# A change to a kernel

A Trainium2 kernel in raw Bass. Each change is traced through the code before it is run; then its result is given, and at the end why.

## The inputs

From the reference program:

~~~python
D_MODEL = 2048
BATCH = 1
SEQ = 512
DEPTH = 1
HEAD_DIM = 128
HEADS_PER_GROUP = 4
DILATED_GROUPS = ((128, 1), (512, 4), (2048, 16))
N_ATTN_HEADS = HEADS_PER_GROUP * len(DILATED_GROUPS)
ATTN_WIDTH = N_ATTN_HEADS * HEAD_DIM
ATTN_OUT_WIDTH = HEADS_PER_GROUP * HEAD_DIM
ATTN_BLOCK = 128
ROPE_THETA = 10000.0
CONV_CHANNELS = D_MODEL // 2
CONV_WIDTH = 31
N_BRANCHES = 2
IN_SPLITS = [ATTN_WIDTH, 2 * ATTN_WIDTH, 3 * ATTN_WIDTH, 3 * ATTN_WIDTH + 2 * CONV_CHANNELS]
IN_COLS = 3 * ATTN_WIDTH + 2 * CONV_CHANNELS + N_BRANCHES * D_MODEL
PEER_HEADS = 8
PEER_N_KEYS = 128
PEER_N_EXPERTS = PEER_N_KEYS * PEER_N_KEYS
PEER_QUERY_DIM = 256
PEER_HALF = PEER_QUERY_DIM // 2
PEER_TOPK = 16
PEER_CHUNK = 128
NORM_EPS = 1e-6
MASK_VALUE = -1e30
kernel_name = 'hybrid_dilated_conformer_peer_block'
_drawn_inputs = setup_inputs
def setup_inputs(seed: int = 0) -> dict:
    key = jax.random.key(seed)
    ks = jax.random.split(key, 20)
    f32 = jnp.float32
    D = D_MODEL
    nrm = lambda k, shape, scale: jax.random.normal(k, shape, f32) * scale
    return {
        'x': nrm(ks[0], (BATCH, SEQ, D), 1.0),
        'c': nrm(ks[1], (BATCH, D), 1.0),
        'positions': (jnp.arange(SEQ, dtype=jnp.int32)[None, :]
                      + jax.random.randint(ks[2], (BATCH, 1), 0, 4096, dtype=jnp.int32)),
        'ada_w': nrm(ks[3], (DEPTH, D, 6 * D), 0.5 * D ** -0.5),
        'ada_b': nrm(ks[4], (DEPTH, 6 * D), 0.01),
        'norm_gains': 1.0 + nrm(ks[5], (DEPTH, 4, D), 0.05),
        'w_in': nrm(ks[6], (DEPTH, D, IN_COLS), D ** -0.5),
        'w_attn_o': nrm(ks[7], (DEPTH, ATTN_OUT_WIDTH, D), ATTN_OUT_WIDTH ** -0.5),
        'conv_w': nrm(ks[8], (DEPTH, CONV_WIDTH, 1, CONV_CHANNELS), CONV_WIDTH ** -0.5),
        'conv_b': nrm(ks[9], (DEPTH, CONV_CHANNELS), 0.01),
        'conv_ln_g': 1.0 + nrm(ks[10], (DEPTH, CONV_CHANNELS), 0.05),
        'conv_ln_b': nrm(ks[11], (DEPTH, CONV_CHANNELS), 0.01),
        'w_conv_o': nrm(ks[12], (DEPTH, CONV_CHANNELS, D), CONV_CHANNELS ** -0.5),
        'w_out': nrm(ks[13], (DEPTH, D, D), D ** -0.5),
        'peer_w_q': nrm(ks[14], (DEPTH, D, PEER_HEADS * PEER_QUERY_DIM), D ** -0.5),
        'peer_sub_keys': nrm(ks[15], (DEPTH, PEER_HEADS, 2, PEER_N_KEYS, PEER_HALF), PEER_HALF ** -0.5),
        'peer_down': nrm(ks[16], (DEPTH, PEER_N_EXPERTS, D), D ** -0.5),
        'peer_up': nrm(ks[17], (DEPTH, PEER_N_EXPERTS, D), (PEER_HEADS * PEER_TOPK) ** -0.5),
    }
def setup_inputs(seed=0):
    import zlib
    import numpy as np
    out = dict(_drawn_inputs(seed))
    spreads = {}
    factors = {'conv_ln_b': 3.607}
    for name, (base, spread) in spreads.items():
        noise = np.random.default_rng([zlib.crc32(name.encode()), seed]).standard_normal(out[name].shape)
        drawn = base * np.exp(spread * noise) if base else spread * noise
        out[name] = __import__('jax').numpy.asarray(drawn.astype(out[name].dtype))
    for name, factor in factors.items():
        out[name] = (out[name] * factor).astype(out[name].dtype)
    return out
~~~

## The kernel

This version passes the check below. Parts that the changes do not touch are left out, as marked.

~~~python
import concourse.bass as bass
from concourse import mybir
from contextlib import ExitStack
import itertools
D = 2048
S = 512
P = 128
DH = 128
HG = 4
NG = 3
DILATIONS = (1, 4, 16)
AW = NG * HG * DH
CC = D // 2
CW = 31
CO = CC // P
PH = 8
TK = 16
KT = D // P
TT = S // P
NT = 512
EPS = 1e-6
SCALE = float(DH) ** -0.5
MASK = -1e30
# ... lines 24 to 35 stand in the diff
    return (p, 0, 128) if p < 128 + DRAIN else (p - DRAIN, 128, BLOCKS)
C_ID = 0
C_ONE = C_ID + P
C_SEL = C_ONE + P
# ... lines 40 to 48 left out
S_ADAB = S_C + KT
S_GAIN = S_ADAB + 6 * KT
S_CB = S_GAIN + 4 * KT
# ... lines 52 to 56 left out
PI = 3.1415925
PI_C1 = 6.28125
PI_C2 = 0.0019350051879882812
PI_C3 = TWO_PI - PI_C1 - PI_C2
# ... lines 61 to 74 stand in the diff
                v += 4
            else:
                a += 4
    return done, act, dve
# ... lines 79 to 99 stand in the diff
    for b in range(count):
        s = b % few if b < change else (b - change) % more
        table.append((s, fills.get(s, 0), last.get(s)))
        fills[s] = fills.get(s, 0) + 1
        last[s] = b
    return table
D_KB, U_KB = (64, 72, 80, 0, 8), (88, 96, 104, 16, 169)
# ... lines 107 to 113 stand in the diff
        on_dve |= {(5 + 3 * g, 2), (5 + 3 * g, 3), (6 + 3 * g, 0), (6 + 3 * g, 1), (6 + 3 * g, 2)}
    count, n = {}, [0, 0]
    for chunk in itertools.product(range(13), range(4)):
        n[chunk in on_dve] += 1
        count[chunk] = n[chunk in on_dve]
    return on_dve, count
# ... lines 120 to 132 left out
def block_kernel(nc, x, ada_w, w_in, w_attn_o, w_conv_o, w_out, w_q, down, up, keysT, pos, small, const, out):
# ... lines 134 to 141 left out
    with ctx:
# ... lines 143 to 149 left out
        ps = psum[:, :].rearrange("p (b n) -> p b n", b=8)
# ... lines 151 to 186 left out
        cv = u[:, :, 0:S]
# ... lines 188 to 193 left out
        attnT = view(161, HG, S)
# ... lines 195 to 213 left out
        ident = cst[:, C_ID:C_ID + P]
        ones = cst[:, C_ONE:C_ONE + P]
# ... lines 216 to 225 left out
        tring = [view(kb, 4, NT) for kb in T_KB]
        x_row = [view(kb, D) for kb in T_KB]
        hT = view(32, KT, S)
        mixT = view(112, KT, S)
# ... lines 230 to 232 left out
        sqt = view(185, HG, S - P)
        keys = [view(104, KT, P), view(169, KT, P)]
        sc = [view(kb, KT, P) for kb in (169, 144, 152, 160)]
# ... lines 236 to 262 left out
        scr_o = nc.dram_tensor("attn_parts", [NG, S, OW], fp32, kind="Internal").ap()
# ... lines 264 to 274 left out
        w_in_sem = [sem(f"w_in{s}") for s in range(4)]
# ... lines 276 to 319 left out
        t_in = [sem(f"t_in{s}") for s in range(len(T_KB))]
        t_used = sem("t_used")
        g_done = sem("g_done")
        act_took = sem("act_took")
        dve_took = sem("dve_took")
        mix_ready = sem("mix_ready")
        adaT_done = sem("adaT_done")
        modc_ready = sem("modc_ready")
        sqs_used = sem("sqs_used")
        sq2_ready = sem("sq2_ready")
        ss_done = sem("ss_done")
        std2_ready = sem("std2_ready")
        h2n_ready = sem("h2n_ready")
        h2_ready = sem("h2_ready")
        keys_in = sem("keys_in")
        gap2_ready = sem("gap2_ready")
        exp2_ready = sem("exp2_ready")
        routed = sem("routed")
# ... lines 338 to 359 left out
        def _(sp):
            def ada_load(q):
                for i in range(4):
                    for j in range(2):
                        n = 8 * q + 2 * i + j
                        if n >= 4:
                            sp.wait_ge(ada_used, n - 3)
# ... lines 367 to 372 left out
            def early_load(G, half):
                phase = EARLY.index(G)
                j, q = phase // 2, 2 * (phase % 2) + half
                for i in range(4):
                    n = 8 * phase + 4 * half + i
                    if n >= 4:
                        sp.wait_ge(early_used, n - 3)
                    nc.sync.dma_start(early_ada[phase][i], ada_w[i * NT:(i + 1) * NT, (2 + j) * D + q * NT:(2 + j) * D + (q + 1) * NT]
                                      .rearrange("(k p) c -> p k c", p=P)).then_inc(early_in[i], 16)
            def w_load(c0, G):
                for s in range(4):
                    if G - 1 in EARLY and s == 0:
                        if G - 1 == EARLY[1]:
                            sp.wait_ge(glu_ready, 8)
                        if G - 1 > EARLY[1]:
                            heads = HG * ((G - 5) // 3)
                            sp.wait_ge(pv_done, heads)
                            sp.wait_ge(z_ready, heads)
                        early_load(G - 1, 0)
                    if s < 3:
                        sp.wait_ge(w_used, 3 * (G - 1) + s + 1)
                    else:
                        sp.wait_ge(proj_done, 4 * G)
# ... lines 396 to 402 left out
            w_load(GLU0 + CC + NT, 2)
            w_load(GLU0 + NT, 3)
            for g in range(NG):
                for part in range(3):
                    w_load(g * NT + part * AW, 4 + 3 * g + part)
            at = 0
            def put(dst, src):
                nonlocal at
                s, _, prev = T_SLOT[at]
                if prev is not None:
                    whole, value = ENDS[prev]
                    sp.wait_ge(g_done if whole else t_used, value)
                nc.sync.dma_start(dst[s], src).then_inc(t_in[s], 16)
                at += 1
            def rows(w, r0, n, c0):
                put([r[:, 0:n // P, :] for r in tring], w[r0:r0 + n, c0:c0 + NT].rearrange("(k p) c -> p k c", p=P))
            def stores(J):
                sp.wait_ge(out_ready, J + 1)
                r0 = 32 * J
# ... lines 422 to 464 stand in the diff
        @block.gpsimd
        def _(pool):
            def low(G, s):
# ... lines 468 to 480 left out
            for n in range(2 * KT):
                if n >= 4:
                    pool.wait_ge(ada2_used, n - 3)
                j, i = 2 + n // KT, n % KT
                nc.gpsimd.dma_start(ada_ring[n % 4], ada_w[i * P:(i + 1) * P, (2 + j) * D:(3 + j) * D]).then_inc(ada2_in[n % 4], 16)
# ... lines 486 to 491 left out
            pool.wait_ge(ada2_used, 2 * KT)
            for first, last in ((0, 128), (128, BLOCKS)):
                for i in range(first, last + UP_LAG):
                    if i < last:
                        s, _, prev = D_SLOT[i]
                        if i % 128 < 32 and i % 8 == 0:
                            pool.wait_ge(routed, 4 * (i // 128) + i % 128 // 8 + 1)
# ... lines 499 to 505 stand in the diff
                        s, _, prev = U_SLOT[b]
# ... lines 507 to 513 stand in the diff
            def mm(o, a, b, start, stop):
                return nc.tensor.matmul(o, a, b, start=start, stop=stop)
            pe.wait_ge(consts_in, 32)
            def transpose_x(k):
                if k >= 3:
                    pe.wait_ge(h_high, k - 2)
                for t in range(TT):
                    ins = nc.tensor.transpose(ps[:, k % 3, t * P:(t + 1) * P], xt[:, t, k * P:(k + 1) * P], ident)
                ins.then_inc(xT_done, 1)
            def columns(bank, at, sums, count):
                for k in range(count):
                    ins = mm(ps[:, bank, at + k:at + k + 1], sums[:, k * P:(k + 1) * P], ones[:, 0:1], True, True)
                return ins
            def product(o, a_high, a_low, b_high, b_low, start, stop):
                mm(o, a_high, b_high, start, False)
                mm(o, a_high, b_low, False, False)
                return mm(o, a_low, b_high, False, stop)
            def split_ready(G, s):
                pe.wait_ge(w_low_dve if (G, s) in LOW_ON_DVE else w_low_done, LOW_COUNT[G, s])
            def project_chunk(G, half, s):
                split_ready(G, s)
                for m in range(4):
                    cols = slice(m * P, (m + 1) * P)
# ... lines 537 to 589 left out
            for g, dil in enumerate(DILATIONS):
# ... lines 591 to 604 left out
                def scores(h):
                    H = HG * g + h
                    if h >= 2:
                        pe.wait_ge(s_read, H - 1)
                    S_ = psum[:, 1024 * (h % 2):1024 * (h % 2) + 1024].rearrange("p (b k) -> p b k", b=TT)
                    for b in range(TT):
                        qb = q_sb[:, h, b * P:(b + 1) * P]
                        if g == 0:
                            pb = max(b - 1, 0)
                            mm(S_[:, b, 0:P], qb, k_sb[:, h, pb * P:(pb + 1) * P], True, True)
                        ins = mm(S_[:, b, P:2 * P], qb, k_sb[:, h, b * P:(b + 1) * P], True, True)
                    ins.then_inc(s_done, 1)
# ... lines 617 to 666 left out
            def modulation_columns(j):
# ... lines 668 to 671 left out
                pe.wait_ge(ada2_used, KT * (j - 1))
                columns(7, KT * j, acc[j % 2], KT).then_inc(adaT_done, 1)
            def g3_rows():
                pe.wait_ge(modc_ready, 3)
                for kb in range(4):
                    for c in range(4):
                        ins = mm(ps[32 * c:32 * c + 32, 7, kb * P:(kb + 1) * P],
                                 modc[:, 3, 4 * c + kb:4 * c + kb + 1].to_broadcast([P, 32]), ident, True, True)
                ins.then_inc(g3_done, 1)
# ... lines 681 to 692 left out
            def weighted_rows(b):
                s, fills, _ = U_SLOT[b]
                J = b // 32
# ... lines 696 to 703 left out
            def z_sum(J):
                pe.wait_ge(zsq_ready, J + 1)
                pe.wait_ge(h2r_ready, 4 * (J + 1) if J in (3, GROUPS - 1) else 4 * (J + 2))
                mm(ps[:, 7, 0:1], same, zq[:, 0:1], True, True).then_inc(zss_done, 1)
            def x2_rows(J):
                pe.wait_ge(zstd_ready, J + 1)
                for kb in range(4):
                    for c in range(4):
                        ins = mm(ps[32 * c:32 * c + 32, 7, kb * P:(kb + 1) * P],
                                 mixT[:, 4 * c + kb, 32 * J:32 * J + 32], ident, True, True)
                ins.then_inc(x2r_done, 1)
            pos_ = 0
            def retrieve(upto):
                nonlocal pos_
                while pos_ < upto:
                    b, first, last = place(pos_)
                    if b % 32 == 0 and b < last:
                        for i in range(4):
                            h2_quarter(b // 32, i)
                    if first <= b - LAG < last:
                        weighted_rows(b - LAG)
                    J = b // 32 - 1
                    if first <= 32 * J < last and b % 32 == 25:
                        z_sum(J)
                    if first <= 32 * J < last and b % 32 == 27:
                        x2_rows(J)
                    pos_ += 1
            chunk_at = 0
            def chunk_in():
# ... lines 733 to 834 stand in the diff
            st = Steps(act, act_step)
            A = nc.scalar.activation
            nc.scalar.dma_start(sml, small).then_inc(consts_in, 16)
            nc.scalar.dma_start(cst, const).then_inc(consts_in, 16)
            nc.scalar.dma_start(cosT.bitcast(i32), pos[0:1, :].to_broadcast([P, S])).then_inc(pos_in, 16)
# ... lines 840 to 842 left out
            A(csil, sml[:, S_C:S_C + KT], ACT.Silu).then_inc(csil_ready, 1)
# ... lines 844 to 846 left out
            A(std[:, 0:TT], ssq[:, 0:TT], ACT.Sqrt, scale=1.0 / D, bias=eps).then_inc(std_ready, 1)
# ... lines 848 to 882 left out
            for g in range(NG):
# ... lines 884 to 918 left out
                for b in range(TT):
                    rows = scr_o[g, b * P:(b + 1) * P, :] if g == 0 else scr_o[g].rearrange("(l r) c -> r l c", r=TT)[b]
                    nc.scalar.dma_start(rows, o_sb[:, b, :]).then_inc(o_stored, 16)
# ... lines 922 to 934 left out
            for c in range(CO):
                act.wait_ge(ln_centred, c + 1)
                A(sq[:, c, :], cv[:, c, :], ACT.Square).then_inc(ln_sq, 1)
# ... lines 938 to 944 left out
            def attention_turned(t):
                act.wait_ge(attnT_done, t + 1)
                A(attnT[:, :, t * P:(t + 1) * P], ps[:, 4 + t % 2, :].rearrange("p (h d) -> p h d", h=HG), ACT.Copy).then_inc(attnT_ready, 1)
            def gate_exp(t, n):
                act.wait_ge(gap2_ready, 4 * t + n + 1)
                g_ = gate[:, 2 * n:2 * n + 2, :]
                A(g_, g_, ACT.Exp).then_inc(exp2_ready, 1)
            def h2_quarters(J):
                for i in range(4):
# ... lines 954 to 956 left out
                    A(h2r[:, i * NT:(i + 1) * NT], ps[:, 7, :], ACT.Copy).then_inc(h2r_ready, 1)
# ... lines 958 to 972 left out
            def z_std(J):
                act.wait_ge(zss_done, J + 1)
                A(zq[:, 1:2], ps[:, 7, 0:1], ACT.Sqrt, scale=1.0 / D, bias=eps).then_inc(zstd_ready, 1)
            pos_ = 0
            def retrieve(upto):
                nonlocal pos_
                while pos_ < upto:
                    b, first, last = place(pos_)
                    if b % 32 == 0 and b < last:
                        h2_quarters(b // 32)
                    unit = b // 16 - 1
                    if first <= 16 * unit < last:
                        if b % 16 == 3:
                            unit_gelu(unit)
                        if 7 <= b % 16 < 15:
                            block_weights(16 * unit + 2 * (b % 16 - 7))
                            block_weights(16 * unit + 2 * (b % 16 - 7) + 1)
                    J = b // 32 - 1
                    if first <= 32 * J < last and b % 32 == 24:
                        z_squares(J)
# ... lines 993 to 1057 stand in the diff
                            act.wait_ge(g_done, DONE[c, "sc", i - 1] + 4)
                        A(sqt[:, m, 0:n], ps[:, m, 0:n], ACT.Copy).then_inc(act_took, 1)
                    for m in range(4):
                        act.wait_ge(g_done, DONE[c, "sc", i] + m + 1)
# ... lines 1062 to 1076 stand in the diff
            st = Steps(dve, dve_step)
            V = nc.vector
            dve.wait_ge(consts_in, 32)
            dve.wait_ge(pos_in, 16)
# ... lines 1081 to 1131 left out
            def conv_pair(c0, lows, early=None):
                if c0:
                    dve.wait_ge(conv_ready, c0)
                last = {}
                for j in range(1, CW):
                    for c in (c0, c0 + 1):
                        total, tap, src = conv_sum[c - c0], sc_w[:, c, j:j + 1], u[:, c, j:j + S]
# ... lines 1139 to 1191 left out
            def rope(dst, g, h, bank, n):
                dve.wait_ge(proj_done, n)
                dil = DILATIONS[g]
                src = ps[:, bank, :]
# ... lines 1196 to 1241 left out
            for c in range(CO):
                V.scalar_tensor_tensor(cv[:, c, :], ps[:, 7, :], -1.0 / CC, cv[:, c, :], ALU.mult, ALU.add).then_inc(ln_centred, 1)
# ... lines 1244 to 1266 left out
            for c in range(CO):
                V.tensor_tensor(cv[:, c, :], cv[:, c, :], ln_r, ALU.mult).then_inc(ln_norm, 1)
# ... lines 1269 to 1324 left out
            def in_blocks(buf, t, j, s, n):
                at = 32 * j + 8 * n
                return buf[32 * s:32 * s + 32, t % 2, at:at + 8].rearrange("p (h q) -> p h q", h=2)
            def route(t, n, step):
# ... lines 1329 to 1355 left out
                else:
                    for j in range(4):
                        for s in range(4):
                            rows = picked[32 * j:32 * j + 32].rearrange("p h b (q s) -> p h b q s", s=4)
                            ins = V.scalar_tensor_tensor(in_blocks(idx4, t, j, s, n), rows[:, :, 0, :, s], float(P),
                                                         rows[:, :, 1, :, s], ALU.mult, ALU.add)
                    ins.then_inc(routed, 1)
            def gates(t, n):
                dve.wait_ge(exp2_ready, 4 * t + n + 1)
                g_ = gate[:, 2 * n:2 * n + 2, :]
                st.link(V.tensor_reduce(den, g_, AX, ALU.add))
                st.link(V.reciprocal(rden, den))
                for j in range(4):
                    for s in range(4):
                        rows = g_[32 * j:32 * j + 32].rearrange("p h (q s) -> p h q s", s=4)
                        ins = V.tensor_tensor(in_blocks(gate4, t, j, s, n), rows[:, :, :, s],
                                              rden[32 * j:32 * j + 32].unsqueeze(2).to_broadcast([32, 2, 4]), ALU.mult)
                ins.then_inc(gate_ready, 1)
            def dot(b):
                s, fills, _ = D_SLOT[b]
# ... lines 1376 to 1380 left out
            def unit_act(n):
# ... lines 1382 to 1385 left out
                at = 16 * (n % 8)
                V.tensor_tensor(actv[:, n % 2, :], gel[:, n % 2, :], gate4[:, n // 8 % 2, at:at + 16], ALU.mult).then_inc(act_ready, 1)
# ... lines 1388 to 1399 left out
            def retrieve(upto):
                nonlocal pos_
                while pos_ < upto:
                    b, first, last = place(pos_)
                    J = b // 32 - 1
                    if first <= 32 * J < last and b % 32 == 28:
                        finish(J)
                    if b < last:
                        dot(b)
                    unit = b // 16 - 1
# ... lines 1410 to 1416 stand in the diff
                        if step == 20:
# ... lines 1418 to 1442 stand in the diff
                        dve.wait_ge(act_took, ATOOK[c, "gc", cg] + m + 1)
                        dve.wait_ge(g_done, DONE[c, "co", cg] + m + 1)
                        V.tensor_tensor(sgc[:, m, 0:n], sgc[:, m, 0:n], ps[:, m, 0:n], ALU.mult).then_inc(dve_took, 1)
                    for m in range(4):
# ... lines 1447 to 1453 stand in the diff
                            modulation(0)
                            modulation(1)
                        if cg == 2:
# ... lines 1457 to 1464 stand in the diff
                    st.did(V.tensor_tensor(y_, y_, row[:, 0:n].unsqueeze(1).to_broadcast(wide), ALU.mult))
                st.seen(st.n)
                for t in range(n // P):
                    tokens_t = slice(t0 + t * P, t0 + (t + 1) * P)
                    for m in range(4):
                        dve.wait_ge(g_done, DONE[c, "x", t] + m + 1)
                        for k in range(4):
                            ins = V.scalar_tensor_tensor(mixT[:, 4 * m + k, tokens_t], hT[:, 4 * m + k, tokens_t],
# ... lines 1473 to 1495 stand in the diff
    import numpy as np
    c = np.zeros((P, C_END), np.float32)
    c[:, C_ID:C_ID + P] = np.eye(P)
# ... lines 1499 to 1515 left out
def kernel(x, c, positions, ada_w, ada_b, norm_gains, w_in, w_attn_o, conv_w, conv_b, conv_ln_g, conv_ln_b,
           w_conv_o, w_out, peer_w_q, peer_sub_keys, peer_down, peer_up):
# ... lines 1518 to 1526 left out
    keysT = np.asarray(peer_sub_keys).reshape(2 * PH, P, P).transpose(2, 0, 1).reshape(P, 2 * PH * P)
    ins = {
        "x": np.asarray(x)[0], "ada_w": np.asarray(ada_w)[0], "w_in": np.asarray(w_in)[0],
        "w_attn_o": np.asarray(w_attn_o)[0], "w_conv_o": np.asarray(w_conv_o)[0], "w_out": np.asarray(w_out)[0],
        "w_q": np.asarray(peer_w_q)[0], "down": np.asarray(peer_down)[0], "up": np.asarray(peer_up)[0],
        "keysT": keysT, "pos": np.asarray(positions), "small": small, "const": constants(),
    }
    nc = bacc.Bacc("TRN2", target_bir_lowering=False, num_devices=1)
    arrays, args = {}, []
    for name, a in ins.items():
        arrays[f"in_{name}"] = np.ascontiguousarray(a)
        args.append(nc.dram_tensor(f"in_{name}", a.shape, mybir.dt.from_np(a.dtype), kind="ExternalInput").ap())
# ... lines 1539 to 1542 left out
~~~

## The check

Each version is built for the chip and then run in the instruction-level simulator with its race detector on. The run must end, and the outputs must be finite and agree with the reference within bounds. A version can fail by a data race, a semaphore race, a deadlock, NaN or inf, wrong values, a read of memory that it has not written, or a refusal by the build. The simulator fills memory that was never written with NaN and refuses most reads of bytes that still belong to an earlier tile.

## Change 1, to the kernel above

~~~diff
--- before.py
+++ after.py
@@ -24,12 +24,14 @@
 LOWEST = -3.4028235e38
 GLU0 = 3 * AW
 GATE0 = GLU0 + 2 * CC
-TAIL = ((0, P), (P, S - P))
+STAGES = (("mix", 0, P), ("rest", 0, P), ("mix", P, S - P), ("rest", P, P), ("rest", 2 * P, S - 2 * P))
+NTH = [sum(k == kind for k, _, _ in STAGES[:c]) for c, (kind, _, _) in enumerate(STAGES)]
+FIRST = 2
 GROUPS = TT * 4
 BLOCKS = GROUPS * 32
 LAG = 24
 UP_LAG = 22
-WIDE = 160
+WIDE = 208
 DRAIN = 32
 END = BLOCKS + DRAIN + 64
 def place(p):
@@ -61,14 +63,17 @@
 ROUND = 12582912.0
 def mix_at(k):
     return 12 - 4 * (k // 4) + k % 4
+def tail_groups(c):
+    stage, t0, n = STAGES[c]
+    if stage == "mix":
+        return [(kind, cg, k) for cg in range(4) for kind, k in (("ga", 4), ("gc", 4), ("ao", 2), ("co", 2))]
+    return ([("out", i, 4) for i in range(4)] + [("x", t, 1) for t in range(n // P)]
+            + [(kind, i, k) for i in range(4) for kind, k in (("q", 4), ("sc", 0))])
 def tail_counts():
     done, act, dve = {}, {}, {}
     d = a = v = 0
-    for c, (t0, n) in enumerate(TAIL):
-        groups = [(kind, cg) for cg in range(4) for kind in ("ga", "gc", "ao", "co")]
-        groups += [("out", i) for i in range(4)] + [("x", t) for t in range(n // P)]
-        groups += [(kind, i) for i in range(4) for kind in ("q", "sc")]
-        for kind, i in groups:
+    for c in range(len(STAGES)):
+        for kind, i, _ in tail_groups(c):
             done[c, kind, i], act[c, kind, i], dve[c, kind, i] = d, a, v
             d += 4
             if kind in ("ao", "co", "x"):
@@ -79,21 +84,29 @@
 DONE, ATOOK, VTOOK = tail_counts()
 def chunk_ends():
     out, plain = [], 0
-    for c, (t0, n) in enumerate(TAIL):
-        groups = [(kind, cg, k) for cg in range(4) for kind, k in (("ga", 4), ("gc", 4), ("ao", 2), ("co", 2))]
-        groups += [("out", i, 4) for i in range(4)] + [("x", t, 1) for t in range(n // P)] + [("q", i, 4) for i in range(4)]
-        for kind, i, k in groups:
+    for c in range(len(STAGES)):
+        for kind, i, k in tail_groups(c):
             for _ in range(k - 1):
                 plain += 1
                 out.append((False, plain))
-            out.append((True, DONE[c, kind, i] + 4))
+            if k:
+                out.append((True, DONE[c, kind, i] + 4))
     return out
 ENDS = chunk_ends()
+LAST = len(STAGES) - 1
+TAIL_END = DONE[LAST, "sc", 3] + 4
 def tail_chunks(c):
-    return 4 * 12 + 16 + TAIL[c][1] // P + 16
+    return sum(k for _, _, k in tail_groups(c))
+ALONE = sum(tail_chunks(c) for c in range(FIRST))
 def block_pace():
-    last = 48 + 16 + TAIL[1][1] // P + 4
-    return [min((i + 1) * (128 + DRAIN) // last, 128 + DRAIN) for i in range(tail_chunks(1))]
+    out = [(i + 1) * 106 // 48 for i in range(48)]
+    out += [106 + (i + 1) * (128 + DRAIN - 106) // 17 for i in range(17)]
+    out += [128 + DRAIN + 8 * i for i in range(4) for _ in range(4)]
+    out += [128 + DRAIN + 24 + 3 * (i + 1) // 2 for i in range(tail_chunks(LAST))]
+    assert len(out) == len(ENDS) - ALONE
+    return out
+def reached(chunks):
+    return PACE[chunks - 1 - ALONE] if chunks > ALONE else 0
 PACE = block_pace()
 def slot_table(count, change, few, more):
     table, fills, last = [], {}, {}
@@ -107,7 +120,7 @@
 D_SLOT = slot_table(BLOCKS, WIDE, 3, len(D_KB))
 U_SLOT = slot_table(BLOCKS, WIDE, 3, len(U_KB))
 T_KB = (0, 8, 16, 24, 96)
-T_SLOT = slot_table(tail_chunks(0) + tail_chunks(1), tail_chunks(0), len(T_KB), 3)
+T_SLOT = slot_table(len(ENDS), ALONE, len(T_KB), 3)
 def low_counts():
     on_dve = {(2, 2), (2, 3), (3, 0), (3, 1)}
     for g in range(NG):
@@ -422,43 +435,43 @@
                 for c in range(4):
                     nc.sync.dma_start(out[r0:r0 + 32, c * NT:(c + 1) * NT], zs[32 * c:32 * c + 32, :]).then_inc(out_stored, 16)
             stored = 0
-            def behind(c):
+            def behind():
                 nonlocal stored
-                if c == 1:
-                    i = at - tail_chunks(0) - 7
-                    while i >= 0 and 32 * stored + 62 <= PACE[i]:
-                        stores(stored)
-                        stored += 1
+                while 32 * stored + 62 + (DRAIN if stored > 3 else 0) <= reached(at - 7):
+                    stores(stored)
+                    stored += 1
             sp.wait_ge(proj_done, 52)
             nc.sync.dma_start(keys[0].rearrange("p k c -> p (k c)"), keysT).then_inc(keys_in, 16)
-            for c, (t0, n) in enumerate(TAIL):
-                for cg in range(4):
-                    for s in range(4):
-                        rows(w_in, s * NT, NT, GATE0 + cg * NT)
-                        behind(c)
-                    for s in range(4):
-                        rows(w_in, s * NT, NT, GATE0 + D + cg * NT)
-                        behind(c)
-                    for s in range(2):
-                        rows(w_attn_o, s * 2 * P, 2 * P, cg * NT)
-                        behind(c)
-                    for s in range(2):
-                        rows(w_conv_o, s * NT, NT, cg * NT)
-                        behind(c)
-                if c == 1:
-                    sp.wait_ge(routed, 4)
-                    nc.sync.dma_start(keys[1].rearrange("p k c -> p (k c)"), keysT).then_inc(keys_in, 16)
-                for i in range(4):
-                    for s in range(4):
-                        rows(w_out, s * NT, NT, i * NT)
-                        behind(c)
-                for t in range(t0 // P, (t0 + n) // P):
-                    put(x_row, x[t * P:(t + 1) * P, :])
-                    behind(c)
-                for i in range(4):
-                    for s in range(4):
-                        rows(w_q, s * NT, NT, i * NT)
-                        behind(c)
+            for c, (kind, t0, n) in enumerate(STAGES):
+                if kind == "mix":
+                    for cg in range(4):
+                        for s in range(4):
+                            rows(w_in, s * NT, NT, GATE0 + cg * NT)
+                            behind()
+                        for s in range(4):
+                            rows(w_in, s * NT, NT, GATE0 + D + cg * NT)
+                            behind()
+                        for s in range(2):
+                            rows(w_attn_o, s * 2 * P, 2 * P, cg * NT)
+                            behind()
+                        for s in range(2):
+                            rows(w_conv_o, s * NT, NT, cg * NT)
+                            behind()
+                else:
+                    if NTH[c] == 1:
+                        sp.wait_ge(routed, 4)
+                        nc.sync.dma_start(keys[1].rearrange("p k c -> p (k c)"), keysT).then_inc(keys_in, 16)
+                    for i in range(4):
+                        for s in range(4):
+                            rows(w_out, s * NT, NT, i * NT)
+                            behind()
+                    for t in range(t0 // P, (t0 + n) // P):
+                        put(x_row, x[t * P:(t + 1) * P, :])
+                        behind()
+                    for i in range(4):
+                        for s in range(4):
+                            rows(w_q, s * NT, NT, i * NT)
+                            behind()
             for J in range(stored, GROUPS):
                 stores(J)
             sp.wait_ge(out_stored, 64 * GROUPS)
@@ -499,7 +512,7 @@
                         if prev is not None:
                             pool.wait_ge(dots_done, prev + 1)
                         if i == WIDE:
-                            pool.wait_ge(g_done, DONE[1, "sc", 3] + 4)
+                            pool.wait_ge(g_done, TAIL_END)
                         gather(down, d_row[s], i, d_in[s])
                     b = i - UP_LAG
                     if b >= first:
@@ -507,7 +520,7 @@
                         if prev is not None:
                             pool.wait_ge(u_used, prev + 1)
                         if b == WIDE:
-                            pool.wait_ge(g_done, DONE[1, "sc", 3] + 4)
+                            pool.wait_ge(g_done, TAIL_END)
                         gather(up, u_row[s], b, u_in[s])
         @block.tensor
         def _(pe):
@@ -733,102 +746,113 @@
                 s, fills, _ = T_SLOT[chunk_at]
                 pe.wait_ge(t_in[s], 16 * (fills + 1))
                 return s
-            def chunk_out(c):
+            def chunk_out():
                 nonlocal chunk_at
                 chunk_at += 1
-                if c == 1:
-                    retrieve(PACE[chunk_at - 1 - tail_chunks(0)])
-            def tail(c):
-                t0, n = TAIL[c]
-                tok = slice(t0, t0 + n)
-                def group(chunks, per, src, place, free, base, between=None):
-                    for s in range(chunks):
-                        r = tring[chunk_in()]
-                        for m in range(4):
-                            if s == 0 and free is not None:
-                                pe.wait_ge(free, base + m + 1)
-                            for k in range(per):
-                                ins = mm(ps[:, m, 0:n], r[:, k, m * P:(m + 1) * P], src[:, place(per * s + k), tok],
-                                         s == 0 and k == 0, s == chunks - 1 and k == per - 1)
-                            if s == chunks - 1:
-                                ins.then_inc(g_done, 1)
-                        if s < chunks - 1:
-                            ins.then_inc(t_used, 1)
-                        if s == 0 and between is not None:
-                            between()
-                        chunk_out(c)
-                def plain(k):
-                    return k
-                def squares(buf, count, first, last):
-                    for i in range(count):
-                        ins = mm(ps[:, 6, 0:n], ones, buf[:, i, 0:n], first and i == 0, last and i == count - 1)
-                    return ins
+                retrieve(reached(chunk_at))
+            def group(chunks, per, src, place, t0, n, free, base, between=None, behind=None):
+                for s in range(chunks):
+                    r = tring[chunk_in()]
+                    for m in range(4):
+                        if s == 0 and free is not None:
+                            pe.wait_ge(free, base + m + 1)
+                        for k in range(per):
+                            ins = mm(ps[:, m, 0:n], r[:, k, m * P:(m + 1) * P], src[:, place(per * s + k), t0:t0 + n],
+                                     s == 0 and k == 0, s == chunks - 1 and k == per - 1)
+                        if s == chunks - 1:
+                            ins.then_inc(g_done, 1)
+                    if s < chunks - 1:
+                        ins.then_inc(t_used, 1)
+                    if s == 0 and between is not None:
+                        between()
+                    if s < chunks - 1 or behind is None:
+                        chunk_out()
+                if behind is not None:
+                    behind()
+                    chunk_out()
+            def plain(k):
+                return k
+            def mix(c):
+                _, t0, n = STAGES[c]
                 for cg in range(4):
                     if cg:
-                        group(4, 4, hT, plain, dve_took, VTOOK[c, "co", cg - 1])
+                        group(4, 4, hT, plain, t0, n, dve_took, VTOOK[c, "co", cg - 1])
                     elif c == 0:
                         pe.wait_ge(h_joined, 1)
-                        group(4, 4, hT, plain, None, 0)
+                        group(4, 4, hT, plain, t0, n, None, 0)
                         ln_squares()
                     else:
                         pe.wait_ge(h_joined, 4)
-                        group(4, 4, hT, plain, act_took, ATOOK[0, "sc", 3])
-                    group(4, 4, hT, plain, act_took, ATOOK[c, "ga", cg])
+                        group(4, 4, hT, plain, t0, n, act_took, ATOOK[c - 1, "sc", 3])
+                    group(4, 4, hT, plain, t0, n, act_took, ATOOK[c, "ga", cg])
                     if c == 0 and cg == 0:
                         attention_turned(0)
                     if cg == 0:
                         pe.wait_ge(attnT_ready, 1 if c == 0 else TT)
-                    group(2, 2, attnT, plain, act_took, ATOOK[c, "gc", cg])
+                    group(2, 2, attnT, plain, t0, n, act_took, ATOOK[c, "gc", cg])
                     if cg == 0:
                         pe.wait_ge(convT_ready, CO)
-                    group(2, 4, cv, plain, dve_took, VTOOK[c, "ao", cg])
+                    group(2, 4, cv, plain, t0, n, dve_took, VTOOK[c, "ao", cg])
                     if c == 0 and cg == 0:
                         for t in range(1, TT):
                             attention_turned(t)
                     if c == 0 and cg == 2:
                         modulation_columns(2)
+            def rest(c):
+                (_, t0, n), r = STAGES[c], NTH[c]
+                def squares(buf, count, first, last):
+                    for i in range(count):
+                        ins = mm(ps[:, 6, 0:n], ones, buf[:, i, 0:n], first and i == 0, last and i == count - 1)
+                    return ins
                 for i in range(4):
                     def before():
                         if i:
                             pe.wait_ge(act_took, ATOOK[c, "out", i])
                             squares(sqt, 4, i == 1, False).then_inc(sqs_used, 1)
-                    if i == 0:
-                        pe.wait_ge(mix_ready, 16 * (c + 1))
-                        group(4, 4, mixT, mix_at, dve_took, VTOOK[c, "co", 3], before)
+                    if i == 0 and STAGES[c - 1][0] == "mix":
+                        pe.wait_ge(mix_ready, 16 * (NTH[c - 1] + 1))
+                        group(4, 4, mixT, mix_at, t0, n, dve_took, VTOOK[c - 1, "co", 3], before)
+                    elif i == 0:
+                        group(4, 4, mixT, mix_at, t0, n, act_took, ATOOK[c - 1, "sc", 3], before)
                     else:
-                        group(4, 4, mixT, mix_at, act_took, ATOOK[c, "out", i - 1], before)
-                    if c == 0 and i == 0:
+                        group(4, 4, mixT, mix_at, t0, n, act_took, ATOOK[c, "out", i - 1], before)
+                    if r == 0 and i == 0:
                         modulation_columns(3)
                 pe.wait_ge(act_took, ATOOK[c, "out", 3] + 4)
                 squares(sqt, 4, False, True).then_inc(ss_done, 1)
-                for t in range(t0 // P, (t0 + n) // P):
-                    r = x_row[chunk_in()]
+                for t in range(n // P):
+                    x_t = x_row[chunk_in()]
                     for m in range(4):
-                        if t > t0 // P:
-                            pe.wait_ge(dve_took, VTOOK[c, "x", t - t0 // P - 1] + m + 1)
+                        if t:
+                            pe.wait_ge(dve_took, VTOOK[c, "x", t - 1] + m + 1)
                         for k in range(4):
-                            ins = nc.tensor.transpose(ps[:, m, k * P:(k + 1) * P], r[:, (4 * m + k) * P:(4 * m + k + 1) * P], ident)
+                            ins = nc.tensor.transpose(ps[:, m, k * P:(k + 1) * P], x_t[:, (4 * m + k) * P:(4 * m + k + 1) * P], ident)
                         ins.then_inc(g_done, 1)
-                    chunk_out(c)
+                    chunk_out()
                 for kk in range(8):
-                    pe.wait_ge(sq2_ready, 8 * c + kk + 1)
+                    pe.wait_ge(sq2_ready, 8 * r + kk + 1)
                     ins = squares(sqt[:, 2 * (kk % 2):2 * (kk % 2) + 2, :], 2, kk == 0, kk == 7)
                     ins.then_inc(sqs_used if kk < 7 else ss_done, 1)
-                pe.wait_ge(h2_ready, KT * (c + 1))
-                pe.wait_ge(keys_in, 16 * (c + 1))
+                pe.wait_ge(h2_ready, KT * (r + 1))
+                pe.wait_ge(keys_in, 16 if r == 0 else 32)
                 for i in range(4):
+                    def scores():
+                        for m in range(4):
+                            pe.wait_ge(act_took, ATOOK[c, "q", i] + m + 1)
+                            for t in range(n // P):
+                                ins = mm(ps[:, m, t * P:(t + 1) * P], sqt[:, m, t * P:(t + 1) * P], keys[min(r, 1)][:, 4 * i + m, :], True, True)
+                            ins.then_inc(g_done, 1)
                     if i == 0:
-                        group(4, 4, hT, plain, dve_took, VTOOK[c, "x", n // P - 1])
+                        group(4, 4, hT, plain, t0, n, dve_took, VTOOK[c, "x", n // P - 1], None, scores)
                     else:
-                        group(4, 4, hT, plain, act_took, ATOOK[c, "sc", i - 1])
-                    for m in range(4):
-                        pe.wait_ge(act_took, ATOOK[c, "q", i] + m + 1)
-                        for t in range(n // P):
-                            ins = mm(ps[:, m, t * P:(t + 1) * P], sqt[:, m, t * P:(t + 1) * P], keys[c][:, 4 * i + m, :], True, True)
-                        ins.then_inc(g_done, 1)
-            tail(0)
-            g3_rows()
-            tail(1)
+                        group(4, 4, hT, plain, t0, n, act_took, ATOOK[c, "sc", i - 1], None, scores)
+            for c, (kind, _, _) in enumerate(STAGES):
+                if c == FIRST:
+                    g3_rows()
+                if kind == "mix":
+                    mix(c)
+                else:
+                    rest(c)
             retrieve(END)
         @block.scalar
         def _(act):
@@ -993,65 +1017,65 @@
                     if first <= 32 * J < last and b % 32 == 26:
                         z_std(J)
                     t, n = b // 128 + 1, (b % 128 - 44) // 24
-                    if first and t < TT and b % 128 >= 44 and (b % 128 - 44) % 24 == 0 and n < 4:
+                    if t == TT - 1 and b % 128 >= 44 and (b % 128 - 44) % 24 == 0 and n < 4:
                         gate_exp(t, n)
                     pos_ += 1
             chunk_at = 0
-            def passed(c, chunks):
+            def passed(chunks):
                 nonlocal chunk_at
                 chunk_at += chunks
-                if c == 1:
-                    retrieve(PACE[chunk_at - 1 - tail_chunks(0)])
-            def tail(c):
-                t0, n = TAIL[c]
+                retrieve(reached(chunk_at))
+            def mix(c):
+                _, t0, n = STAGES[c]
                 tok = slice(t0, t0 + n)
                 for cg in range(4):
-                    passed(c, 3)
+                    passed(3)
                     for m in range(4):
                         act.wait_ge(g_done, DONE[c, "ga", cg] + m + 1)
                         A(mixT[:, mix_at(4 * cg + m), tok], ps[:, m, 0:n], ACT.Sigmoid).then_inc(act_took, 1)
                     if c == 0 and cg == 0:
                         conv_activation()
-                    if c == 1 and cg == 0:
-                        gate_exp(0, 3)
-                    passed(c, 4)
+                    passed(4)
                     for m in range(4):
                         act.wait_ge(g_done, DONE[c, "gc", cg] + m + 1)
                         if c or cg:
-                            act.wait_ge(mix_ready, 16 * c + 4 * cg)
+                            act.wait_ge(mix_ready, 16 * NTH[c] + 4 * cg)
                         elif m == 0:
                             act.wait_ge(lnsq_done, 1)
                         A(sgc[:, m, 0:n], ps[:, m, 0:n], ACT.Sigmoid).then_inc(act_took, 1)
                     if c == 0 and cg == 0:
                         for t in range(TT):
                             attention_turned(t)
-                    passed(c, 5)
+                    passed(5)
+            def rest(c):
+                (_, t0, n), r = STAGES[c], NTH[c]
+                tok = slice(t0, t0 + n)
                 for i in range(4):
-                    passed(c, 3)
+                    passed(3)
                     for m in range(4):
                         act.wait_ge(g_done, DONE[c, "out", i] + m + 1)
                         A(hT[:, 4 * i + m, tok], ps[:, m, 0:n], ACT.Copy)
-                        if i == 0 and m == 0:
-                            act.wait_ge(mix_ready, 16 * (c + 1))
+                        if i == 0 and m == 0 and STAGES[c - 1][0] == "mix":
+                            act.wait_ge(mix_ready, 16 * (NTH[c - 1] + 1))
                         if i and m == 0:
-                            act.wait_ge(sqs_used, 10 * c + i)
+                            act.wait_ge(sqs_used, 10 * r + i)
                         A(sqt[:, m, 0:n], ps[:, m, 0:n], ACT.Square).then_inc(act_took, 1)
-                    passed(c, 1)
-                act.wait_ge(ss_done, 2 * c + 1)
+                    passed(1)
+                act.wait_ge(ss_done, 2 * r + 1)
                 A(row[:, 0:n], ps[:, 6, 0:n], ACT.Sqrt, scale=1.0 / D, bias=eps).then_inc(std2_ready, 1)
-                passed(c, n // P)
+                passed(n // P)
                 act.wait_ge(dve_took, VTOOK[c, "x", n // P - 1] + 4)
                 for kk in range(8):
                     if kk >= 2:
-                        act.wait_ge(sqs_used, 10 * c + 3 + kk - 1)
+                        act.wait_ge(sqs_used, 10 * r + 3 + kk - 1)
                     A(sqt[:, 2 * (kk % 2):2 * (kk % 2) + 2, 0:n], mixT[:, 2 * kk:2 * kk + 2, tok], ACT.Square).then_inc(sq2_ready, 1)
-                act.wait_ge(ss_done, 2 * c + 2)
+                act.wait_ge(ss_done, 2 * r + 2)
                 A(row[:, 0:n], ps[:, 6, 0:n], ACT.Sqrt, scale=1.0 / D, bias=eps).then_inc(std2_ready, 1)
                 for k in range(KT):
-                    act.wait_ge(h2n_ready, 4 * c + k // 4 + 1)
+                    act.wait_ge(h2n_ready, 4 * r + k // 4 + 1)
                     A(hT[:, k, tok], hT[:, k, tok], ACT.Identity, scale=modc[:, 2, k:k + 1], bias=modc[:, 1, k:k + 1]).then_inc(h2_ready, 1)
                 for i in range(4):
-                    passed(c, 3)
+                    passed(3)
                     for m in range(4):
                         act.wait_ge(g_done, DONE[c, "q", i] + m + 1)
                         if m == 0 and i:
@@ -1062,15 +1086,18 @@
                         for t in range(t0 // P, (t0 + n) // P):
                             ins = A(sc[t][:, 4 * i + m, :], ps[:, m, t * P - t0:(t + 1) * P - t0], ACT.Copy)
                         ins.then_inc(act_took, 1)
-                    passed(c, 1)
+                    passed(1)
                     if i:
-                        gate_exp(c, i - 1)
-                if c == 0:
+                        gate_exp(r, i - 1)
+                gate_exp(r, 3)
+            for c, (kind, _, _) in enumerate(STAGES):
+                if c == FIRST:
                     act.wait_ge(g3_done, 1)
                     A(g3r, ps[:, 7, :], ACT.Copy).then_inc(g3_ready, 1)
-            tail(0)
-            tail(1)
-            gate_exp(1, 3)
+                if kind == "mix":
+                    mix(c)
+                else:
+                    rest(c)
             retrieve(END)
         @block.vector
         def _(dve):
@@ -1410,7 +1437,7 @@
                     if b % 16 == 5 and first <= 16 * unit < last:
                         unit_act(unit)
                     t, n = b // 128 + 1, (b % 128 - 28) // 24
-                    if first and t < TT and b % 128 >= 28 and n < 4:
+                    if t == TT - 1 and b % 128 >= 28 and n < 4:
                         step = (b % 128 - 28) % 24
                         if step % 2 == 0 and step < 12:
                             route(t, n, step // 2)
@@ -1418,25 +1445,23 @@
                             gates(t, n)
                     pos_ += 1
             chunk_at = 0
-            def passed(c, chunks):
+            def passed(chunks):
                 nonlocal chunk_at
                 chunk_at += chunks
-                if c == 1:
-                    retrieve(PACE[chunk_at - 1 - tail_chunks(0)])
-            def tail(c):
-                t0, n = TAIL[c]
+                retrieve(reached(chunk_at))
+            def mix(c):
+                _, t0, n = STAGES[c]
                 tok = slice(t0, t0 + n)
-                wide = [P, 4, n]
                 for cg in range(4):
                     if c == 0:
                         condition(2 + cg // 2, 8 * (cg % 2), 8 * (cg % 2) + 5)
-                    passed(c, 9)
+                    passed(9)
                     for m in range(4):
                         dve.wait_ge(act_took, ATOOK[c, "ga", cg] + m + 1)
                         dve.wait_ge(g_done, DONE[c, "ao", cg] + m + 1)
                         mixed = mixT[:, mix_at(4 * cg + m), tok]
                         V.tensor_tensor(mixed, mixed, ps[:, m, 0:n], ALU.mult).then_inc(dve_took, 1)
-                    passed(c, 2)
+                    passed(2)
                     if c == 0:
                         condition(2 + cg // 2, 8 * (cg % 2) + 5, 8 * (cg % 2) + 6)
                     for m in range(4):
@@ -1447,7 +1472,7 @@
                         dve.wait_ge(dve_took, VTOOK[c, "co", cg] + m + 1)
                         mixed = mixT[:, mix_at(4 * cg + m), tok]
                         V.tensor_tensor(mixed, mixed, sgc[:, m, 0:n], ALU.add).then_inc(mix_ready, 1)
-                    passed(c, 1)
+                    passed(1)
                     if c == 0:
                         condition(2 + cg // 2, 8 * (cg % 2) + 6, 8 * (cg % 2) + 8)
                         if cg == 0:
@@ -1457,8 +1482,12 @@
                             modulation(2)
                 if c == 0:
                     modulation(3)
-                passed(c, 16)
-                dve.wait_ge(std2_ready, 2 * c + 1)
+            def rest(c):
+                (_, t0, n), r = STAGES[c], NTH[c]
+                tok = slice(t0, t0 + n)
+                wide = [P, 4, n]
+                passed(16)
+                dve.wait_ge(std2_ready, 2 * r + 1)
                 st.link(V.reciprocal(row[:, 0:n], row[:, 0:n]))
                 for i in range(4):
                     y_ = hT[:, 4 * i:4 * i + 4, tok]
@@ -1473,23 +1502,26 @@
                                                          modc[:, 0, 4 * m + k:4 * m + k + 1], ps[:, m, k * P:(k + 1) * P],
                                                          ALU.mult, ALU.add)
                         ins.then_inc(dve_took, 1)
-                    passed(c, 1)
-                dve.wait_ge(std2_ready, 2 * c + 2)
+                    passed(1)
+                dve.wait_ge(std2_ready, 2 * r + 2)
                 dve.wait_ge(dve_took, VTOOK[c, "x", n // P - 1] + 4)
                 st.link(V.reciprocal(row[:, 0:n], row[:, 0:n]))
                 for i in range(4):
                     V.tensor_tensor(hT[:, 4 * i:4 * i + 4, tok], mixT[:, 4 * i:4 * i + 4, tok],
                                     row[:, 0:n].unsqueeze(1).to_broadcast(wide), ALU.mult).then_inc(h2n_ready, 1)
                 for i in range(4):
-                    passed(c, 4)
+                    passed(4)
                     dve.wait_ge(act_took, ATOOK[c, "sc", i] + 4)
                     for step in range(6):
-                        route(c, i, step)
+                        route(r, i, step)
                     if i:
-                        gates(c, i - 1)
-                gates(c, 3)
-            tail(0)
-            tail(1)
+                        gates(r, i - 1)
+                gates(r, 3)
+            for c, (kind, _, _) in enumerate(STAGES):
+                if kind == "mix":
+                    mix(c)
+                else:
+                    rest(c)
             retrieve(END)
 _OUT = ((1, S, D), "float32")
 def constants():
~~~

### Trace

1. Hunks in diff order.
 - Constants: `TAIL` becomes five `STAGES`, with `NTH` = [0,0,1,1,2] and `FIRST` = 2. `WIDE` goes from 160 to 208.
 - `tail_groups`, `tail_counts`, `chunk_ends`: rebuilt for the new sequence of `g_done`, `act_took` and `dve_took` values.
 - `block_pace`, `reached`, `T_SLOT`: a new pace, and a ring of five slots that becomes three after `ALONE`.
 - SP: load order, `behind`, and the wait for `keys[1]`.
 - Pool: `TAIL_END` gates the extra D and U slots.
 - PE: `group`, `mix` and `rest`, with the scores moved ahead of the last `chunk_out`.
 - ACT and DVE: `mix` and `rest`; `retrieve` now routes only t = 3, while `rest` routes r = 0, 1, 2.

2. Table lengths. A mix stage has 4*(4+4+2+2) = 48 chunks. A rest stage has 16 + n/128 + 16, so 33, 33 and 34. `ALONE` = 81, as `tail_chunks(0)` was before. After that come 48+33+34 = 115, and `block_pace` appends 48+17+16+34 = 115, so its assert holds. For "sc", `k` is 0 and `if k:` adds no end, while `d += 4` still counts it. SP issues the ring loads in the same order.

3. Bank hand-overs across stages. Stage 2's first "ga" waits on `ATOOK[c - 1, "sc", 3]` plus m+1, which is stage 1's evacuation. Stage 3 follows a mix and waits on `VTOOK[c - 1, "co", 3]`. Stage 4 follows a rest and takes the `elif i == 0` branch with `ATOOK[3,"sc",3]`. Could ACT overwrite `sqt` in stage 4 with no `mix_ready` wait? The last PE readers are stage 3's scores. ACT waits `g_done` of the later "out" group, and the Trainium skill's TensorE page states that matmuls complete in program order. This closes.

4. Per-rest counters. `sqs_used` gains 3 from "out" and 7 from the kk loop, so 10 per rest, matching `10 * r`. `ss_done` gains 2, `sq2_ready` 8, `h2n_ready` 4 and `h2_ready` 16. `mix_ready` needs 16*(NTH[2]+1) = 32 at stage 3, which two mixes supply. `keys_in` is 16 for r = 0 and 32 afterwards; stage 4 reuses `keys[1]`. That load waits `routed` 4, after the routes have finished with `sc[0]`, also at 169.

5. Shapes. `sqt` is S-P = 384 wide and the largest n is still 384, in mix; rest uses 128 or 256. Stage 4 covers t = 2 and 3, so `sc[2]` and `sc[3]` are both written. `sc[3]` at 160 lies over `attnT` at 161, whose last PE read is in stage 2; PE order and `g_done` place the write later. Rest writes `hT` and `mixT` only over its own tokens, after every stage 2 read of `hT`.

6. Does `route(2, i)` overwrite indices still in use? `in_blocks` picks `t % 2`, so t = 2 replaces t = 0. Position 160 is where b becomes 128, after the first 128 blocks and their drain. `finish(3)` runs on DVE at b = 156, behind the PE rows of all these blocks; those rows need the up gathers. Stage 4 starts past 184, so the half is free. For t = 3, the route in `retrieve` starts at b = 284, and `finish(7)` runs first at that same b. This closes too.

7. The interleaving in stage 3: can `retrieve` ask for blocks not yet routed? The q groups have PACE 160, 168, 176, 184.
 - DVE at i = 0 goes only to 160, then does `route(1,0)`, making `routed` 5.
 - At i = 1 it goes to 168: dots 128 to 135, whose gather needs 5. Then `route(1,1)`.
 - At i = 2, dots 136 to 143 need 6. At i = 3, dots 144 to 151 need 7. Block 152 needs 8, and its position 184 is reached only in stage 4, after `route(1,3)`.
 The `unit_act(8)` at b = 149 needs gates for n = 0 and 1; `gates(1,0)` and `gates(1,1)` ran at i = 1 and i = 2. Unit 9 comes at b = 165, position 197, after `gates(1,3)`.

8. Do the other engines wait in a circle there? ACT at i = 3 passes three chunks and reaches 184 before evacuating q. Its `unit_gelu(8)` at b = 147 needs dots through 143, which DVE does at i = 2. Its first weights, at b = 151, need `unit_act(8)`, within DVE's retrieve to 184. That retrieve precedes DVE's wait for sc 3, so it does not depend on that evacuation. PE's first weighted row of the half is b = 152, outside this range. PE runs scores before the fourth `chunk_out`, matching ACT, which passes that chunk after evacuating sc. No cycle appears.

9. Stage 4 x rows. PE retrieves to 184+25 = 209 after x0 and then transposes x1 after `dve_took` of x0. ACT has `passed(n // P)` and may reach 211 before its dve wait; PE at 209 needs only ACT's earlier work. DVE passes one chunk after each x. This order advances.

10. `WIDE` = 208 against the gate. Pool stops at i = 208 until `TAIL_END`. Before the last scores PE has reached at most 184+49 = 233, b = 201, whose weighted row is 177. Up gather 177 is issued at i = 199. DVE needs at most dot 203 at 235. No engine needs block 208 before `TAIL_END`. The slots at 0, 8, 16 and 169 are first reused behind that gate, when the T ring and `keys[1]` are finished.

11. SP `behind`. J = 3 needs 158, past `finish(3)` at 156; J = 4 needs 128+62+32 = 222, past `finish(4)` at position 220. Seven chunks of slack exceed the three-slot ring, so the loads PE needs for that progress are already issued.

12. Gates and t = 3. `gate_exp(r, 3)` moved to the end of `rest` on ACT, after DVE can issue `route(r,3)`; DVE's `gates(r,3)` is last too. `exp2_ready` rises in t order 0, 1, 2, then 3 in `retrieve`, so `4 * t + n + 1` stays right. The condition `t == TT - 1` implies b from 256 to 383, beyond 235, so it runs after the tail. `place` as a parameter of `group` shadows only there.

13. Hidden lines of `route`, `dot` and the ACT waits for i = 0 are unprinted and carry some links. The riskiest access is `route(2, i)` into the half used by t = 0; `finish(3)` ahead of it on DVE closes it. Next is the interleaved routing of t = 1, closed by the 8-position pace. The forecast is a pass.

Verdict before the run: it passes the check (chance of passing: 82 in 100).

### Result

The version passed the check. It also gave the right result on a Trainium2 chip.

## Why change 1 passed

A near version deadlocked:

~~~text
DeadlockException: Deadlock detected!
simulate(): machine quiescent with 13 timeline(s) still parked — deadlock:
  Core 0: PE waits for ACT, ACT waits for PE.
  Core 0: PE is stuck at I-12963 (EventSemaphore, just before kernel.py:528): diag_ready (Sem216) is 160 and must be >= 161. ACT I-17778 (Activation, kernel.py:986) would add 1, but comes 9 instructions after I-17765, where ACT is stuck; 351 more instructions would add to it.
  Core 0: ACT is stuck at I-17765 (Activation, kernel.py:1082): g_done (Sem182) is 260 and must be >= 261. PE I-12970 (Matmult, kernel.py:528) would add 1, but comes 6 instructions after I-12963, where PE is stuck; 27 more instruction
~~~

From that version to this one:

~~~diff
--- before.py
+++ after.py
@@ -751,5 +751,5 @@
                 chunk_at += 1
                 retrieve(reached(chunk_at))
-            def group(chunks, per, src, place, t0, n, free, base, between=None):
+            def group(chunks, per, src, place, t0, n, free, base, between=None, behind=None):
                 for s in range(chunks):
                     r = tring[chunk_in()]
@@ -766,4 +766,8 @@
                     if s == 0 and between is not None:
                         between()
+                    if s < chunks - 1 or behind is None:
+                        chunk_out()
+                if behind is not None:
+                    behind()
                     chunk_out()
             def plain(k):
@@ -833,13 +837,14 @@
                 pe.wait_ge(keys_in, 16 if r == 0 else 32)
                 for i in range(4):
+                    def scores():
+                        for m in range(4):
+                            pe.wait_ge(act_took, ATOOK[c, "q", i] + m + 1)
+                            for t in range(n // P):
+                                ins = mm(ps[:, m, t * P:(t + 1) * P], sqt[:, m, t * P:(t + 1) * P], keys[min(r, 1)][:, 4 * i + m, :], True, True)
+                            ins.then_inc(g_done, 1)
                     if i == 0:
-                        group(4, 4, hT, plain, t0, n, dve_took, VTOOK[c, "x", n // P - 1])
+                        group(4, 4, hT, plain, t0, n, dve_took, VTOOK[c, "x", n // P - 1], None, scores)
                     else:
-                        group(4, 4, hT, plain, t0, n, act_took, ATOOK[c, "sc", i - 1])
-                    for m in range(4):
-                        pe.wait_ge(act_took, ATOOK[c, "q", i] + m + 1)
-                        for t in range(n // P):
-                            ins = mm(ps[:, m, t * P:(t + 1) * P], sqt[:, m, t * P:(t + 1) * P], keys[min(r, 1)][:, 4 * i + m, :], True, True)
-                        ins.then_inc(g_done, 1)
+                        group(4, 4, hT, plain, t0, n, act_took, ATOOK[c, "sc", i - 1], None, scores)
             for c, (kind, _, _) in enumerate(STAGES):
                 if c == FIRST:
~~~

The easiest place to break is the q groups of stage 4, where `retrieve` mixes block work with score evacuation. `block_pace` gives the four chunks of its first q group 212, 214, 215 and 217. ACT does `passed(3)`, so it stops at 215. Then it evacuates q and the scores, and only `passed(1)` takes it to 217. The weights of block 160 belong to b = 183, position 215, so ACT makes them after the scores. PE's `weighted_rows(160)` is at b = 184, position 216, inside `retrieve(217)`.

In the near version `group` called `chunk_out()` after the fourth chunk, before the scores. PE then waited for `diag_ready` 161 at 160, most likely in `weighted_rows(160)`, whose body is left out. ACT waited for `g_done` 261. Stage 4's `DONE[c, "sc", 0]` counts to 260, so 261 is its first score column, which PE had not issued: a cycle.

Here `if s < chunks - 1 or behind is None:` holds back the last `chunk_out()`, and `behind()` issues the scores first. ACT can then evacuate them and reach position 215. The rule comes from the code: each engine's program order must let the producer pass its own wait first.

The trace in hindsight. The forecast was right. Step 8 names the deciding order, "PE runs scores before the fourth `chunk_out`", but works it only for stage 3, where no weighted row is due; the q groups of stage 4, where the order decides, were not traced, and step 13 ranks other risks higher.

Step 10 is false in "b = 201, whose weighted row is 177": `retrieve(233)` ends at position 232, so b = 200 and row 176. Its "dot 203 at 235" is also false: the last dot is 202. Both stay below 208, so its conclusion stands. Step 5's "after every stage 2 read of `hT`" is false for stage 1, which writes `hT` before stage 2 runs; that is harmless, because stage 2's own groups read only tokens from 128 on, and the interleaved block work reads the tokens that stage 1 wrote. The result settles the doubts over the left-out bodies of `route` and `dot`, on which step 13 says links rest, for this run.

To carry over. When block work is interleaved with another stage's groups on several engines, compare the exact position each engine reaches before and after each hand-over in every stage, and check that no engine consumes a block whose producer still waits for that engine's next instruction.
